# A change to a kernel

A Trainium2 kernel in raw Bass. Each change is traced through the code before it is run; then its result is given, and at the end why.

## The inputs

From the reference program:

~~~python
D_MODEL = 1024
BATCH = 1
SEQ = 1024
DEPTH = 2
CTX_LEN = 256
GRID_W = 64
D_BRANCH = D_MODEL // 2
N_EVEN = (DEPTH + 1) // 2
N_ODD = DEPTH // 2
POOL_WINDOWS = (2, 4, 8, 16)
POOL_GROUP = D_BRANCH // len(POOL_WINDOWS)
SHORT_CONV_W = 3
RWKV_HEAD = 64
RWKV_HEADS = D_BRANCH // RWKV_HEAD
D_DECAY_LORA = 32
D_AAA_LORA = 32
D_GATE_LORA = 96
CONF_CONV_W = 31
EVEN_IN = 6 * D_BRANCH
ODD_IN = 8 * D_BRANCH
NORM_EPS = 1e-6
LNX_EPS = 64e-5
CONF_LN_EPS = 1e-5
_first_inputs = first_inputs
_narrow_inputs = first_inputs
DEPTH_2 = 1
N_ATT_HEADS = 8
ATT_HEAD_DIM = 64
ATT_WIDTH = N_ATT_HEADS * ATT_HEAD_DIM
KV_LATENT = 128
IDX_HEADS = 4
IDX_DIM = 64
TOPK_MAX = 256
Q_BLOCK = 128
N_MLP_GROUPS = 8
MLP_GROUP_DIM = 64
MLP_WIDTH = N_MLP_GROUPS * MLP_GROUP_DIM
CHUNK = 128
MIX_WIDTH = ATT_WIDTH + MLP_WIDTH
D_FF = 2816
DEEPNORM_ALPHA = float((2 * DEPTH_2) ** 0.25)
DEEPNORM_BETA = float((8 * DEPTH_2) ** -0.25)
LN_EPS = 1e-5
_first_inputs_2 = second_inputs
def setup_inputs(seed=0):
    out = dict(first_inputs(seed))
    for name, value in second_inputs(seed + 1).items():
        if name != "x":
            out[name + "_2"] = value
    return out
def setup_inputs(seed=0):
    import zlib
    import numpy as np
    out = dict(_drawn_inputs(seed))
    spreads = {}
    factors = {'kv_norm_g_2': 2.745}
    for name, (base, spread) in spreads.items():
        noise = np.random.default_rng([zlib.crc32(name.encode()), seed]).standard_normal(out[name].shape)
        drawn = base * np.exp(spread * noise) if base else spread * noise
        out[name] = __import__('jax').numpy.asarray(drawn.astype(out[name].dtype))
    for name, factor in factors.items():
        out[name] = (out[name] * factor).astype(out[name].dtype)
    return out
~~~

## The kernel

This version passes the check below. Parts that the changes do not touch are left out, as marked.

~~~python
from contextlib import ExitStack, contextmanager
import itertools
import concourse.bass as bass
import numpy as np
from concourse import mybir
P = 128
D = 1024
KD = D // P
SEQ = 1024
CTX = 256
T = SEQ + CTX
DB = 512
JB = DB // P
LINE = 64
PAD_T = SEQ + 2 + CTX
# ... lines 16 to 27 left out
HALF = 64
# ... lines 29 to 42 left out
        self.base = 0
# ... lines 44 to 63 left out
def program(nc, A):
# ... lines 65 to 69 left out
    dram = lambda name, shape: nc.dram_tensor(name, shape, fp32)
# ... lines 71 to 73 left out
    scan_in = dram("scan_in", [8, JB, P, PAD_T])
# ... lines 75 to 79 left out
    S_R, S_K, S_V, S_KK, S_LD0, S_A0, S_LD1, S_A1 = range(8)
    with root:
        def sb(ctx, name, shape):
            return ctx.enter_context(nc.sbuf_tensor(name, shape, fp32))
        def sem(name):
            return Sem(nc, root, name)
        def two_views(ctx, name, shape, dtypes=(fp32, fp32r)):
            at = -(-nc.sbuf_base // 32) * 32
            first = ctx.enter_context(nc.sbuf_tensor(name, shape, dtypes[0]))
            return first, nc.alloc_sbuf_tensor_at(name + "_again", shape, dtypes[1], offset=at)
        PS = root.enter_context(nc.psum_tensor("PS", [P, 8 * 512], fp32))
        def bank(b, n=512, at=0):
            return PS[:, b * 512 + at:b * 512 + at + n]
# ... lines 93 to 100 left out
        def v(name, j=0, n=1):
            return vec[:, VCOL[name] + j:VCOL[name] + j + n]
        dve_step, act_step, pool_step = sem("dve_step"), sem("act_step"), sem("pool_step")
# ... lines 104 to 108 left out
        stored = [sem(f"stored{s}") for s in range(2)]
        w_high = [sem(f"w_high{s}") for s in range(2)]
        w_low = [sem(f"w_low{s}") for s in range(2)]
        parts_ready = sem("parts_ready")
        high_ready = sem("high_ready")
# ... lines 114 to 123 left out
            def _(pool):
                for q in credited:
                    pool.sem_inc(q.h, 1)
                    q.base += 1
                for e, i in EPS.items():
                    nc.gpsimd.memset(epsc[:, i:i + 1], e).then_inc(pool_step.h, 1)
                nc.gpsimd.memset(avg[:, :], 1.0 / D).then_inc(pool_step.h, 1)
        pool_step.base += 5
        STAT_BANKS = (6, 7, 2)
        squared, summed, totalled = sem("squared"), sem("summed"), sem("totalled")
        class Totals:
# ... lines 135 to 145 left out
            def square(self, act, gi, n):
                t, w = self.span(gi)
                i = gi * KD + n
                if i >= 2:
                    used, at = divmod(i - 2, KD)
                    if at == KD - 1:
                        act.wait_ge(totalled.h, totalled.base + sum(len(q) for q in self.groups[:used + 1]))
                    else:
                        act.wait_ge(summed.h, summed.base + used * (KD - 1) + at + 1)
                nc.scalar.activation(self.tile(gi, n), xT[:, n, t:t + w], ACT.Square).then_inc(squared.h, 1)
            def add(self, dve, gi, n):
                t, w = self.span(gi)
                acc = self.acc[:, t:t + w]
                if self.squares:
                    dve.wait_ge(squared.h, squared.base + gi * KD + n + 1)
                if n == 0:
                    nc.vector.tensor_copy(acc, self.tile(gi, 0)).then_inc(summed.h, 1)
                else:
                    dve.wait_ge(summed.h, summed.base + gi * (KD - 1) + n)
                    nc.vector.tensor_tensor(acc, acc, self.tile(gi, n), ALU.add).then_inc(summed.h, 1)
            def reduce(self, pe, gi):
                n = KD - 1
                t0, _ = self.span(gi)
                pe.wait_ge(summed.h, summed.base + (gi + 1) * n)
# ... lines 170 to 172 left out
                if self.squares:
                    pe.wait_ge(squared.h, squared.base + (gi + 1) * KD)
                for c in self.groups[gi]:
                    t, w = self.chunks[c]
                    nc.tensor.matmul(bank(STAT_BANKS[c], w), avg[:, :], self.tile(gi, n)[:, t - t0:t - t0 + w], start=False,
                                     stop=True).then_inc(totalled.h, 1)
# ... lines 179 to 187 left out
        class Parts:
            def __init__(self, ctx, name, kt, width):
                self.high = ctx.enter_context(nc.sbuf_tensor(f"{name}_high", [P, kt, width], fp32r))
                self.low = ctx.enter_context(nc.sbuf_tensor(f"{name}_low", [P, kt, width], fp32r))
        def high_part(out, x):
            return nc.scalar.activation(out, x, ACT.Copy)
        def low_part(out, x, high):
            return nc.vector.tensor_tensor(out, x, high.bitcast(fp32), ALU.subtract)
        class Weights:
            def __init__(self, ctx, name, kt):
                self.raw, self.raw_rest = two_views(ctx, f"{name}_raw", [P, 2, kt, P])
                self.high = ctx.enter_context(nc.sbuf_tensor(f"{name}_wh", [P, 2, kt, P], fp32r))
# ... lines 200 to 203 left out
            def cut_high(self, act, n, s, kt=None):
                act.wait_ge(w_loaded[s].h, w_loaded[s].base + n * 16 + 16)
                act.wait_ge(tile_done[s].h, tile_done[s].base + n)
                high_part(self.high[:, s, 0:kt], self.raw[:, s, 0:kt]).then_inc(w_high[s].h, 1)
            def cut_low(self, dve, n, s, kt=None):
                dve.wait_ge(w_high[s].h, w_high[s].base + n + 1)
                low_part(self.low[:, s, 0:kt], self.raw[:, s, 0:kt], self.high[:, s, 0:kt]).then_inc(w_low[s].h, 1)
# ... lines 211 to 236 left out
        rstd_ready, scaled, var_summed = sem("rstd_ready"), sem("scaled"), sem("var_summed")
        VAR_BANKS = (2, 5)
        class Cut:
# ... lines 240 to 255 left out
            def on_act(self, act, cs):
                for c in cs:
                    t, w = self.chunks[c]
                    for k in range(self.kt):
                        self.await_rows(act, c, k)
                        high_part(self.parts.high[:, k, t:t + w], self.src[:, k, t:t + w]).then_inc(high_ready.h, 1)
            def on_dve(self, dve, cs):
                for c in cs:
                    t, w = self.chunks[c]
                    for k in range(self.kt):
                        dve.wait_ge(high_ready.h, high_ready.base + self.count(c, k))
                        low_part(self.parts.low[:, k, t:t + w], self.src[:, k, t:t + w],
                                 self.parts.high[:, k, t:t + w]).then_inc(parts_ready.h, 1)
# ... lines 269 to 286 left out
        class Norm(Cut):
# ... lines 288 to 383 left out
            def invert(self, dve, c):
# ... lines 385 to 387 left out
                nc.vector.reciprocal(rstd, rstd).then_inc(rstd_ready.h, 1)
            def scale(self, dve, c, ks):
# ... lines 390 to 393 left out
                for k in ks:
                    nc.vector.scalar_tensor_tensor(self.t(c, k), xT[:, k, t:t + w], self.gain(k, c), self.std[:, c, 0:w],
                                                   ALU.mult, ALU.mult).then_inc(scaled.h, 1)
# ... lines 397 to 404 left out
            def on_act(self, act):
                for c, (t, w) in enumerate(self.chunks):
# ... lines 407 to 409 left out
                    for k in range(KD):
                        act.wait_ge(scaled.h, self.at(scaled) + self.count(c, k))
# ... lines 412 to 416 left out
                        ins.then_inc(high_ready.h, 1)
# ... lines 418 to 420 left out
            def low(self, dve, c, k):
                t, w = self.chunks[c]
                dve.wait_ge(high_ready.h, high_ready.base + self.count(c, k))
# ... lines 424 to 429 left out
                ins.then_inc(parts_ready.h, 1)
# ... lines 431 to 446 left out
            def early_act(self, act, i, total):
# ... lines 448 to 452 left out
                elif i == 9:
                    act.wait_ge(totalled.h, total + 1)
                    self.root(act, 0)
            def early_dve(self, dve, i, total):
                if self.centre and i == 8:
                    dve.wait_ge(totalled.h, total + 1)
# ... lines 459 to 467 left out
            def on_pool(self, pool):
                if not self.in_place or self.bias is None:
                    return
                for c, (t, w) in enumerate(self.chunks):
                    for k in range(KD):
                        pool.wait_ge(parts_ready.h, parts_ready.base + self.count(c, k))
                        x = xT[:, k, t:t + w]
                        nc.gpsimd.tensor_scalar(x, x, self.bias(k, c), None, ALU.add).then_inc(pool_step.h, 1)
            def await_bias(self, dve, k):
                if self.in_place and self.bias is not None:
                    dve.wait_ge(pool_step.h, pool_step.base + self.count(len(self.chunks) - 1, k))
# ... lines 479 to 485 left out
        def combine_stage(name, ring, w_dram, rhs, chunks, groups, update, squares, norm, primed, following, cut=Cut):
            items = [(gi, m) for gi in range(len(groups)) for m in range(KD)]
            n_items = len(items)
            with ExitStack() as ctx:
# ... lines 490 to 493 left out
                with nc.Block(name) as block:
                    @block.sync
                    def _(sp):
                        for i, (gi, m) in enumerate(items):
                            if i >= 2 or not primed:
                                ring.load(sp, i // 2, i % 2, w_dram[m])
                            if i == 1:
                                head.on_sp(sp)
                        load_following(ring, sp, n_items, following)
                    @block.scalar
                    def _(act):
                        def finish(i):
                            gi, m = items[i]
                            if squares:
                                act.wait_ge(evacuated[i % 2].h, evacuated[i % 2].base + i // 2 + 1)
                                totals.square(act, gi, m)
                        steps = in_turn(n_items, lambda i: ring.cut_high(act, i // 2, i % 2), finish, primed, following)
                        head.lead_act(act)
                        next(steps)
                        head.on_act(act, [0])
                        for i, _ in enumerate(steps):
                            if i == 1:
                                head.on_act(act, range(1, len(chunks)))
                            norm.early_act(act, i, totalled.base)
# ... lines 518 to 540 left out
                    def _(pe):
# ... lines 542 to 546 left out
                        for i, (gi, m) in enumerate(items):
# ... lines 548 to 550 left out
                            for c in groups[gi]:
                                t, w = chunks[c]
                                def ready(k):
                                    pe.wait_ge(parts_ready.h, parts_ready.base + head.count(c, k))
# ... lines 555 to 572 left out
        def deepnorm_update(m, t, w, at, alpha=ALPHA):
            x = xT[:, m, t:t + w]
            return nc.vector.scalar_tensor_tensor(x, x, alpha, PS[:, at:at + w], ALU.mult, ALU.add)
        def in_e_stage(ring, parts, head, following):
# ... lines 577 to 601 left out
            with ExitStack() as ctx:
# ... lines 603 to 614 left out
                with nc.Block("in_e") as block:
                    @block.sync
                    def _(sp):
# ... lines 618 to 621 left out
                        for m in range(n_tiles + 3):
# ... lines 623 to 628 left out
                            if m == 3:
                                sp.wait_ge(parts_ready.h, all_cut)
# ... lines 631 to 639 left out
                    def _(pool):
                        nc.gpsimd.memset(pad[:, :], 0.0).then_inc(pool_step.h, 1)
                    @block.tensor
                    def _(pe):
                        def product(m, c):
# ... lines 645 to 650 left out
                            def ready(k):
                                pe.wait_ge(parts_ready.h, parts_ready.base + head.count(c, k))
# ... lines 653 to 680 left out
                    def _(act):
# ... lines 682 to 704 left out
                        act.wait_ge(parts_ready.h, all_cut)
# ... lines 706 to 712 left out
                    def _(dve):
# ... lines 714 to 723 left out
                        def finish(m):
# ... lines 725 to 729 left out
                            if q == U:
                                if i == 0:
                                    dve.wait_ge(pool_step.h, pool_step.base + 1)
# ... lines 733 to 790 left out
                        dve.wait_ge(parts_ready.h, all_cut)
# ... lines 792 to 816 left out
            pool_step.base += 1
# ... lines 818 to 823 left out
        def mix_stage(u_first):
            NH = 2 * JB
            COPIES = 64 + NH
            KK_W = -(-PAD_T // 3)
            KK_CHUNKS = [(c * KK_W, min(KK_W, PAD_T - c * KK_W)) for c in range(3)]
# ... lines 829 to 853 stand in the diff
                    return (zin[:, 1, 0:SEQ], sq[:, 0, 0:SEQ], sq[:, 2, 0:SEQ], u_first[:, 2, 0:SEQ])[j]
                def zv(j):
# ... lines 856 to 861 stand in the diff
                side = (kk_items(0) + two_items("gate", 0) + kk_items(1) + two_items("gate", 1) + kk_items(2)
                        + two_items("gate", 2) + two_items("bonus", 0) + kk_items(3) + two_items("gate", 3)
                        + two_items("bonus", 1) + two_items("bonus", 2) + two_items("bonus", 3))
                side_at = {item: n for n, item in enumerate(side)}
                def side_bank(n, w):
                    return bank(4 + n % 4, w)
                def side_chunk(kind, c):
                    return (KK_CHUNKS if kind == "kk" else MAIN_CHUNKS)[c]
                def row_end(kind, j):
                    return side_at[kind, j, 2 if kind == "kk" else 1] + 1
# ... lines 872 to 880 stand in the diff
                lo_stored = [sem(f"mx_lo_stored{k}").h for k in range(4)]
                LOUT = (S_LD0, S_LD1, S_A0, S_A1)
                with nc.Block("mix") as block:
                    @block.sync
                    def _(sp):
                        def load_row(to, which, j):
                            sp.dma_start(to, scan_in[which, j][:, 0:SEQ]).then_inc(rv_in[j].h, 16)
                        def store_rates(j):
                            for n in range(2):
                                sp.wait_ge(M["pair_ready"], 12 * j + 10 + 2 * n)
                                for d in range(2):
                                    sp.dma_start(scan_in[LOUT[2 * n + d], j], lout[:, (j % 2) * 4 + 2 * n + d, :])\
# ... lines 893 to 899 stand in the diff
                        def store_bonus(j):
                            sp.wait_ge(M["side_used"], row_end("bonus", j))
                            sp.dma_start(bonus_o[j], zv(j)).then_inc(bon_stored[j % 2].h, 16)
                        sp.dma_start(low1[:, :, :], A["low1"]).then_inc(loaded.h, 16)
# ... lines 904 to 914 stand in the diff
                            sp.wait_ge(q.h, q.base)
                        sp.dma_start(gz[:, 0], gate_in[0]).then_inc(gz_in[0][0].h, 16)
# ... lines 917 to 922 left out
                        sp.wait_ge(M["kk_summed"], JB)
# ... lines 924 to 937 left out
                        store_gate(3)
                        store_bonus(1)
# ... lines 940 to 952 stand in the diff
                            act.wait_ge(u_in[j].h, u_in[j].base + 16)
                            for n in range(3):
                                mu = (3 + n) * 4 + j
                                nc.scalar.activation(um[:, n, j, :], u_row(j)[:, 1:PAD_T + 1], ACT.Copy,
                                                     scale=mu_rest[:, mu:mu + 1]).then_inc(M["rested"], 1)
                        def square(j):
                            act.wait_ge(k_in[j].h, 16)
                            if j >= 3:
                                act.wait_ge(M["kk_summed"], j - 2)
                            nc.scalar.activation(sq[:, j % 3, :], zk[:, j, :], ACT.Square, scale=v("k_k", j))\
                                .then_inc(M["kk_squared"], 1)
                        def pair(i):
                            j, n, c = pairs[i]
                            t, w = PAD_CHUNKS[c]
                            act.wait_ge(M["pair_done"], 2 * i + 2)
                            if j >= 2 and c == 0:
                                act.wait_ge(lo_stored[j % 2 * 2 + n], 32 * (j // 2))
                                act.wait_ge(bon_made.h, bon_made.base + j - 1)
                            for d in range(2):
                                nc.scalar.activation(lout[:, (j % 2) * 4 + 2 * n + d, t:t + w], bank(2 * n + d, w), ACT.Sigmoid,
                                                     bias=v(("w0", "a0")[n], d * 4 + j)).then_inc(M["pair_ready"], 1)
                        def bonus_part(j):
# ... lines 975 to 977 left out
                            if j >= 2:
                                act.wait_ge(M["side_done"], row_end("bonus", j - 2))
# ... lines 980 to 984 left out
                        rest(2)
                        square(1)
# ... lines 987 to 996 stand in the diff
                                .then_inc(M["hid_g_ready"], 1)
                        for j in range(JB):
                            for i in range(6 * j, 6 * j + 6):
                                pair(i)
# ... lines 1001 to 1003 left out
                    def _(dve):
# ... lines 1005 to 1007 left out
                        for j in range(JB):
# ... lines 1009 to 1011 left out
                            nc.vector.tensor_tensor(nb[:, j % 2, :], u_row(j)[:, 0:PAD_T], u_row(j)[:, 2:PAD_T + 2], ALU.add)\
                                .then_inc(M["nb_ready"], 1)
                            dve.wait_ge(M["nb_ready"], j + 1)
                            for n in range(3):
                                mu = (3 + n) * 4 + j
                                o = um[:, n, j, :]
# ... lines 1018 to 1029 stand in the diff
                            dve.wait_ge(rv_in[j].h, 32)
                            link(nc.vector.scalar_tensor_tensor(x, lout[:, j % 2 * 4 + 2, 0:SEQ], v("k_a", j), x, ALU.mult,
                                                                ALU.add))
                            link(nc.vector.tensor_tensor(x, x, zk[:, j, 0:SEQ], ALU.mult))
# ... lines 1034 to 1045 stand in the diff
                                    ins = nc.vector.tensor_tensor(x, x, side_bank(n, w), ALU.mult)
                                ins.then_inc(M["side_used"], 1)
                        def gated_rows(j):
# ... lines 1049 to 1054 left out
                        scaled_rows("kk", 0)
                        gated_rows(0)
                        scaled_rows("kk", 1)
                        bonus(0)
                        gated_rows(1)
                        scaled_rows("kk", 2)
# ... lines 1061 to 1063 left out
                        scaled_rows("kk", 3)
# ... lines 1065 to 1072 left out
                    def _(pe):
                        def low_rank(j):
                            pe.wait_ge(M["mixed"], 3 * j + 3)
                            for c, (t, w) in enumerate(PAD_CHUNKS):
                                for n in range(2):
                                    lo = HALF * n
                                    last = nc.tensor.matmul(PS[lo:lo + HALF, t:t + w], low1[:, j, lo:lo + HALF],
                                                            um[:, n, j, t:t + w], start=j == 0, stop=j == JB - 1,
# ... lines 1081 to 1083 left out
                            for c, (t, w) in enumerate(MAIN_CHUNKS):
                                last = nc.tensor.matmul(bank(HID_GATE_BANKS[c])[0:96], low1_g[:, j, :],
                                                        um[:, 2, j, t:t + w], start=j == 0, stop=j == JB - 1,
# ... lines 1087 to 1089 left out
                        def squares_summed(j):
                            pe.wait_ge(M["kk_squared"], j + 1)
                            for c, t in enumerate(KK_FROM):
                                at, end = 32 * c, min(32 * c + 32, COPIES)
                                last = nc.tensor.matmul(bank(KK_BANK, KK_W)[at:end], heads_in[:, j, at:end],
                                                        sq[:, j % 3, t:t + KK_W], start=j == 0, stop=j == JB - 1,
                                                        skip_group_check=True)
                            last.then_inc(M["kk_summed"], 1)
                        def pair(i):
                            j, n, c = pairs[i]
# ... lines 1100 to 1109 stand in the diff
                            t, w = side_chunk(kind, c)
                            if n >= 4:
# ... lines 1112 to 1118 stand in the diff
                            else:
                                pe.wait_ge(bon_made.h, bon_made.base + j + 1)
                                ins = nc.tensor.matmul(side_bank(n, w), head_ones[:, :], bon(j)[:, t:t + w], start=True, stop=True)
                            ins.then_inc(M["side_done"], 1)
# ... lines 1123 to 1148 stand in the diff
                q.base += 16
            for q in gz_stored + bon_stored:
                q.base += 16 * (JB // 2)
            for q in (bon_part, bon_made):
                q.base += JB
        def scan_stage():
# ... lines 1155 to 1168 left out
            with ExitStack() as ctx:
# ... lines 1170 to 1199 left out
                scan_stored, scan_in_sem = stored[0], slot_in[0]
# ... lines 1201 to 1215 left out
                with nc.Block("scan") as block:
# ... lines 1217 to 1253 left out
                    def _(dve):
                        link = Link(dve, dve_step)
                        r, k_, vv, kk, ld, aa = range(6)
                        def decays(g, p, ds):
                            if g == 0:
                                dve.wait_ge(reset_in.h, reset_in.base + 16)
                                dve.wait_ge(pool_step.h, pool_step.base + 1)
# ... lines 1261 to 1290 left out
                        def operands(g, p):
                            if g:
                                dve.wait_ge(scan_in_sem.h, g * LOADS + scan_in_sem.base)
                            else:
                                dve.wait_ge(pool_step.h, pool_step.base + 4)
# ... lines 1296 to 1408 left out
                    def _(act):
# ... lines 1410 to 1425 left out
                        def identities():
                            act.wait_ge(loaded.h, loaded.base + 16)
                            act.wait_ge(pool_step.h, pool_step.base + 2)
# ... lines 1429 to 1494 left out
                    def _(pool):
# ... lines 1496 to 1504 left out
                        for n, x in enumerate((plog[:, :, :, :, :, :], LMB[:, :, :, :], LMK[:, :, :, :], ST[:, :, :, :])):
                            nc.gpsimd.memset(x, 0.0).then_inc(pool_step.h, 1)
# ... lines 1507 to 1676 left out
        def rwkv_out_stage(yT, ring, following):
            OF, OB, BON, GZ = range(4)
            NH = 2 * JB
# ... lines 1680 to 1683 left out
            with ExitStack() as ctx:
# ... lines 1685 to 1690 left out
                heads_in = sb(ctx, "ro_heads_in", [P, JB, NH])
                heads_out = sb(ctx, "ro_heads_out", [NH, JB, P])
                heads_in_place = sem("ro_heads")
                with nc.Block("rwkv_out") as block:
                    @block.sync
                    def _(sp):
                        for j in range(JB):
                            for n in (OF, OB):
                                sp.dma_start(tin[:, j, n], scan_out[n][:, j]).then_inc(row_in[j].h, 16)
                            if j == 0:
                                sp.dma_start(head_ones[:, :], A["head_ones"]).then_inc(heads_in_place.h, 16)
                                sp.dma_start(heads_in[:, :, :], A["heads_in"]).then_inc(heads_in_place.h, 16)
                                sp.dma_start(heads_out[:, :, :], A["heads_out"]).then_inc(heads_in_place.h, 16)
                        load_following(ring, sp, 0, following)
                        for j in range(JB):
                            for n, src in ((BON, bonus_o[j]), (GZ, gate_o[j])):
                                sp.dma_start(tin[:, j, n], src).then_inc(side_in[j // 2].h, 16)
                        sp.dma_start(yT[:, JB:2 * JB, :], conf_out[:].rearrange("j p t -> p j t")).then_inc(loaded.h, 16)
                    @block.tensor
                    def _(pe):
# ... lines 1711 to 1718 left out
                        def squares_summed(j):
                            pe.wait_ge(rows_kept.h, rows_kept.base + 2 * j + 2)
                            for c, (t, w) in enumerate(MAIN_CHUNKS):
                                last = nc.tensor.matmul(bank(4 + c)[0:NH], heads_in[:, j, :], sq[:, j % 2, t:t + w],
                                                        start=j == 0, stop=j == JB - 1, skip_group_check=True)
                            last.then_inc(heads_summed.h, 1)
# ... lines 1725 to 1738 left out
                    def _(dve):
# ... lines 1740 to 1749 left out
                        for c, (t, w) in enumerate(MAIN_CHUNKS):
                            dve.wait_ge(std_done.h, std_done.base + c + 1)
                            nc.vector.reciprocal(rstd[:, t:t + w], rstd[:, t:t + w]).then_inc(rstd_ready.h, 1)
# ... lines 1753 to 1764 left out
                    def _(act):
                        for j in range(JB):
                            act.wait_ge(rows_centred.h, rows_centred.base + j + 1)
                            rows = PS[:, j % 2 * 1024:j % 2 * 1024 + SEQ]
                            if j >= 2:
                                act.wait_ge(heads_summed.h, heads_summed.base + j - 1)
                            nc.scalar.activation(sq[:, j % 2], rows, ACT.Square).then_inc(rows_kept.h, 1)
                            nc.scalar.activation(o[:, j], rows, ACT.Copy, scale=v("lnx_g", j)).then_inc(rows_kept.h, 1)
                        for m in range(2):
                            ring.cut_high(act, 0, m)
                        act.wait_ge(heads_summed.h, heads_summed.base + JB)
                        for c, (t, w) in enumerate(MAIN_CHUNKS):
                            nc.scalar.activation(rstd[:, t:t + w], bank(4 + c)[0:NH], ACT.Sqrt, scale=1.0 / 64,
                                                 bias=eps_col(64e-5)[0:NH]).then_inc(std_done.h, 1)
                        act.wait_ge(loaded.h, loaded.base + 16)
# ... lines 1780 to 1798 left out
        def in_o_stage(ring, parts, head, u_first):
# ... lines 1800 to 1817 left out
            with ExitStack() as ctx:
# ... lines 1819 to 1826 left out
                with nc.Block("in_o") as block:
                    @block.sync
                    def _(sp):
                        for m in range(2, n_tiles):
                            ring.load(sp, m // 2, m % 2, A["in_o"][tiles[m][0]])
                        for m, (tile, kind, j) in enumerate(tiles):
                            if kind == "plain" and j < U_AHEAD:
                                sp.wait_ge(stored[m % 2].h, stored[m % 2].base + 16 * (stores_ahead(m) + 1))
                                sp.dma_start(u_first[:, j], u_pad[j]).then_inc(landed[j].h, 16)
                    @block.gpsimd
                    def _(pool):
                        nc.gpsimd.memset(zpad[:, :, 0:1], 0.0)
                        nc.gpsimd.memset(zpad[:, :, SEQ + 1:SEQ + 3], 0.0)
                        nc.gpsimd.memset(zpad[:, :, PAD_T + 1:PAD_T + 2], 0.0).then_inc(pool_step.h, 1)
# ... lines 1841 to 2606 left out
        def mixer_stage(mT, ring, head, following):
            NQ, NH = SEQ // P, 8
# ... lines 2609 to 2634 left out
            with ExitStack() as mixer:
# ... lines 2636 to 2729 left out
                        def _(pool):
                            head.on_pool(pool)
# ... lines 2732 to 2970 left out
                def heads_out(j):
# ... lines 2972 to 3016 left out
                    def _(sp):
                        sp.dma_start(causal[:, P:2 * P], A["later"]).then_inc(S["a_loaded"], 16)
                        sp.dma_start(xT[0:NH, 4:6, SEQ:T], A["heads_out"].rearrange("h (k j) t -> h k (j t)", k=2))\
                            .then_inc(S["a_loaded"], 16)
                        sp.wait_ge(S["a_keys"], NH // 2)
                        load_following(ring, sp, 0, following)
# ... lines 3023 to 3105 left out
                    def _(pool):
                        nc.gpsimd.memset(causal[:, 0:P], 0.0)
                        nc.gpsimd.memset(one_row[:, :], 1.0).then_inc(S["a_filled"], 1)
# ... lines 3109 to 3277 left out
                    def _(sp):
                        def load_ada(n):
                            ks = slice(n * pair_k, (n + 1) * pair_k)
                            sp.dma_start(ada[:, ks], A["ada_first"][:, ks]).then_inc(ada_in[n].h, 16)
                        sp.dma_start(vec[:, :], A["vecs"]).then_inc(consts_in.h, 16)
                        sp.dma_start(xT[:, :, SEQ:T], A["ctx"]).then_inc(ctx_in.h, 16)
                        for n in range(PIECES):
                            ks = slice(n * pair_k, (n + 1) * pair_k)
                            sp.dma_start(xT[:, ks, 0:SEQ], A["x"][:, ks]).then_inc(x_in[n].h, 16)
                        load_ada(0)
                        load_ada(1)
                        sp.dma_start(ident[:, :], A["ident"]).then_inc(ident_in.h, 16)
                        for m in range(2):
                            ring.load(sp, 0, m, first_tiles[m])
                        load_ada(2)
                        load_ada(3)
                    @block.scalar
                    def _(act):
                        act.wait_ge(consts_in.h, consts_in.base + 16)
                        nc.scalar.activation(cs[:, :, :], vec[:, VCOL["c"]:VCOL["c"] + 2 * KD].rearrange("p (w k) -> p w k", w=2),
                                             ACT.Silu).then_inc(act_step.h, 1)
                        act.wait_ge(ctx_in.h, ctx_in.base + 16)
                        for n in range(KD):
                            if n % pair_k == 0:
                                act.wait_ge(x_in[n // pair_k].h, x_in[n // pair_k].base + 16)
                            totals.square(act, 0, n)
                        for m in range(2):
                            ring.cut_high(act, 0, m)
                        act.wait_ge(totalled.h, totalled.base + len(ALL_CHUNKS))
                        norm.lead_act(act)
                        act.wait_ge(rows_made.h, rows_made.base + 1)
                        nc.scalar.activation(mod_rows[:, :], bank(ROWS_BANK), ACT.Copy).then_inc(rows_kept.h, 1)
# ... lines 3310 to 3410 left out
    before = (i[:, None] < i[None, :])
# ... lines 3412 to 3416 left out
    for at in (0, 32, 64):
# ... lines 3418 to 3422 left out
    both = lambda m: np.concatenate([m, m.T]) * 1.0
# ... lines 3424 to 3484 left out
    A = {n: nc.dram_tensor("in_" + n, x.shape, fp32, kind="ExternalInput").ap() for n, x in a.items()}
# ... lines 3486 to 3490 left out
~~~

## The check

Each version is built for the chip and then run in the instruction-level simulator with its race detector on. The run must end, and the outputs must be finite and agree with the reference within bounds. A version can fail by a data race, a semaphore race, a deadlock, NaN or inf, wrong values, a read of memory that it has not written, or a refusal by the build. The simulator fills memory that was never written with NaN and refuses most reads of bytes that still belong to an earlier tile.

## Change 1, to the kernel above

~~~diff
--- before.py
+++ after.py
@@ -829,25 +829,26 @@
             KK_FROM = [min(t, PAD_T - KK_W) for t, w in KK_CHUNKS]
             HID_GATE_BANKS, KK_BANK = (3, 7), 6
             with ExitStack() as ctx:
-                um = sb(ctx, "um", [P, 3, JB, PAD_T])
+                um, um_r = two_views(ctx, "um", [P, 3, JB, PAD_T])
                 zin = sb(ctx, "zin", [P, 2, PAD_T + 2])
                 nb = sb(ctx, "nb", [P, 2, PAD_T])
                 zk = sb(ctx, "mx_k", [P, JB, PAD_T])
                 sq = sb(ctx, "kk_sq", [P, 3, PAD_T])
-                nrm = sb(ctx, "kk_norm", [COPIES, KK_W])
-                hid = sb(ctx, "hid", [P, PAD_T])
+                nrm, nrm_rest = two_views(ctx, "kk_norm", [COPIES, KK_W])
+                nrm_high = ctx.enter_context(nc.sbuf_tensor("kk_norm_high", [COPIES, KK_W], fp32r))
                 hid_g = sb(ctx, "hid_g", [96, SEQ])
                 gz = sb(ctx, "gz", [P, JB, SEQ])
                 bonus_at = sb(ctx, "bonus_at", [P, JB])
                 head_ones = sb(ctx, "head_ones", [P, P])
                 low1 = sb(ctx, "low1", [P, JB, P])
                 low1_g = sb(ctx, "low1_g", [P, JB, 96])
-                low2 = sb(ctx, "low2", [P, DB])
                 low2_g = sb(ctx, "low2_g", [96, DB])
                 heads_in = sb(ctx, "heads_in", [P, JB, COPIES])
-                heads_out = sb(ctx, "heads_out", [COPIES, JB, P])
+                heads_out, heads_out_r = two_views(ctx, "heads_out", [COPIES, JB, P])
+                low2_high = ctx.enter_context(nc.sbuf_tensor("low2_high", [P, 4, DB], fp32r))
+                low2_raw, low2_rest = two_views(ctx, "low2", [P, 4, DB])
                 lout = um[:, 0:2].rearrange("p n j t -> p (n j) t")
-                kkr = um[:, 2]
+                hid, kkr = um_r[:, 2, 0:2], um[:, 2, 2:4]
                 def u_row(j):
                     return u_first[:, j] if j < U_AHEAD else zin[:, 0]
                 def zr(j):
@@ -856,6 +857,9 @@
                     return (zin[:, 0, 0:SEQ], sq[:, 1, 0:SEQ], u_first[:, 0, 0:SEQ], u_first[:, 1, 0:SEQ])[j]
                 def bon(j):
                     return nb[:, j % 2, 0:SEQ]
+                tanh = nb[0:HALF, 1, :]
+                low2_in, heads_in_in = summed, totalled
+                low2_cut, hid_cut = high_ready, parts_ready
                 pairs = [(j, n, c) for j in range(JB) for c in range(3) for n in range(2)]
                 kk_items = lambda j: [("kk", j, c) for c in range(3)]
                 two_items = lambda kind, j: [(kind, j, c) for c in range(2)]
@@ -872,9 +876,10 @@
                 k_in = [sem(f"mx_k_in{j}") for j in range(JB)]
                 rv_in = [sem(f"mx_rv_in{j}") for j in range(JB)]
                 names = ("placed", "rested", "nb_ready", "mixed", "low_done", "hid_ready", "hid_g_ready", "kk_squared",
-                         "kk_summed", "kk_root", "kk_inverse", "side_done", "side_used", "kk_stored", "pair_done",
+                         "kk_summed", "kk_root", "kk_inverse", "side_done", "side_used", "pair_done",
                          "pair_ready", "bonus_placed")
                 u_in, gz_stored, bon_stored = landed, slot_free, stored
+                kk_stored = (squared, scaled)
                 gz_in = [(slot_in[0], 16), (slot_in[1], 16), (landed[0], 32), (landed[1], 32)]
                 bon_part, bon_made = std_done, norm_done
                 M = {n: sem("mx_" + n).h for n in names}
@@ -893,7 +898,7 @@
                                         .then_inc(lo_stored[j % 2 * 2 + n], 16)
                         def store_kk(j):
                             sp.wait_ge(M["side_used"], row_end("kk", j))
-                            sp.dma_start(scan_in[S_KK, j], kkr[:, j, :]).then_inc(M["kk_stored"], 16)
+                            sp.dma_start(scan_in[S_KK, j], kkr[:, j % 2, :]).then_inc(kk_stored[j % 2].h, 16)
                         def store_gate(j):
                             sp.wait_ge(M["side_used"], row_end("gate", j))
                             sp.dma_start(gate_o[j], gz[:, j]).then_inc(gz_stored[j % 2].h, 16)
@@ -904,11 +909,15 @@
                         sp.dma_start(low1_g[:, :, :], A["low1_g"]).then_inc(loaded.h, 16)
                         sp.dma_start(zk[:, 0], scan_in[S_K, 0]).then_inc(k_in[0].h, 16)
                         sp.dma_start(zin[:, 0], u_pad[3]).then_inc(u_in[3].h, 16)
-                        sp.dma_start(heads_in[:, :, :], A["heads_in_3"]).then_inc(M["placed"], 16)
+                        sp.dma_start(heads_in[:, :, :], A["heads_in_3"]).then_inc(heads_in_in.h, 16)
                         for j in range(1, JB):
                             sp.dma_start(zk[:, j], scan_in[S_K, j]).then_inc(k_in[j].h, 16)
                         sp.dma_start(heads_out[:, :, :], A["heads_out_3"]).then_inc(M["placed"], 16)
-                        sp.dma_start(low2[:, :], A["low2"]).then_inc(M["placed"], 16)
+                        sp.wait_ge(pool_step.h, pool_step.base + 1)
+                        by_rank = A["low2"].rearrange("(n d r) m -> d r n m", n=2, d=2)
+                        for d in range(2):
+                            for at in (32 * d, HALF + 32 * d):
+                                sp.dma_start(low2_raw[at:at + 32, d::2, :], by_rank[d]).then_inc(low2_in.h, 16)
                         sp.dma_start(low2_g[:, :], A["low2_g"]).then_inc(M["placed"], 16)
                         sp.dma_start(head_ones[:, :], A["head_ones"]).then_inc(M["placed"], 16)
                         for q in stored:
@@ -940,13 +949,21 @@
                         store_rates(3)
                         for j in (2, 3):
                             store_bonus(j)
-                        sp.wait_ge(M["kk_stored"], 16 * JB)
+                        for q in kk_stored:
+                            sp.wait_ge(q.h, q.base + 16 * (JB // 2))
                         for q in lo_stored:
                             sp.wait_ge(q, 32 * JB // 2)
                         for q in gz_stored:
                             sp.wait_ge(q.h, q.base + 16 * (JB // 2))
                         for q in bon_stored:
                             sp.wait_ge(q.h, q.base + 16)
+                    @block.gpsimd
+                    def _(pool):
+                        for q in stored:
+                            pool.wait_ge(q.h, q.base)
+                        nc.gpsimd.memset(low2_raw[:, :, :], 0.0).then_inc(pool_step.h, 1)
+                        pool.wait_ge(M["placed"], 48)
+                        nc.gpsimd.tensor_copy(heads_out_r[:, :, :], heads_out[:, :, :]).then_inc(pool_step.h, 1)
                     @block.scalar
                     def _(act):
                         def rest(j):
@@ -987,10 +1004,13 @@
                         rest(3)
                         square(2)
                         square(3)
+                        act.wait_ge(low2_in.h, low2_in.base + 64)
+                        high_part(low2_high[:, :, :], low2_raw[:, :, :]).then_inc(low2_cut.h, 1)
                         act.wait_ge(M["kk_summed"], JB)
                         nc.scalar.activation(nrm[:, :], bank(KK_BANK, KK_W)[0:COPIES], ACT.Sqrt).then_inc(M["kk_root"], 1)
                         act.wait_ge(M["low_done"], 2)
-                        nc.scalar.activation(hid[0:HALF, :], PS[0:HALF, 0:PAD_T], ACT.Tanh).then_inc(M["hid_ready"], 1)
+                        for out in (tanh, hid[0:HALF, 0, :]):
+                            nc.scalar.activation(out, PS[0:HALF, 0:PAD_T], ACT.Tanh).then_inc(M["hid_ready"], 1)
                         for c, (t, w) in enumerate(MAIN_CHUNKS):
                             act.wait_ge(M["low_done"], 3 + c)
                             nc.scalar.activation(hid_g[:, t:t + w], bank(HID_GATE_BANKS[c])[0:96], ACT.Sigmoid)\
@@ -1018,12 +1038,19 @@
                                 dve.wait_ge(M["rested"], 3 * j + n + 1)
                                 nc.vector.scalar_tensor_tensor(o, nb[:, j % 2, :], mu_half[:, mu:mu + 1], o, ALU.mult,
                                                                ALU.add).then_inc(M["mixed"], 1)
+                        dve.wait_ge(low2_cut.h, low2_cut.base + 1)
+                        low_part(low2_rest[:, :, :], low2_raw[:, :, :], low2_high[:, :, :]).then_inc(hid_cut.h, 1)
                         dve.wait_ge(M["kk_root"], 1)
                         nc.vector.tensor_scalar(nrm[:, :], nrm[:, :], 1e-12, None, ALU.max).then_inc(M["kk_root"], 1)
                         dve.wait_ge(M["kk_root"], 2)
-                        nc.vector.reciprocal(nrm[:, :], nrm[:, :]).then_inc(M["kk_inverse"], 1)
+                        link(nc.vector.reciprocal(nrm[:, :], nrm[:, :]))
+                        link(nc.vector.tensor_copy(nrm_high[:, :], nrm[:, :]))
+                        low_part(nrm_rest[:, :], nrm[:, :], nrm_high[:, :]).then_inc(M["kk_inverse"], 1)
                         dve.wait_ge(M["low_done"], 2)
-                        nc.vector.tensor_copy(hid[HALF:P, :], PS[HALF:P, 0:PAD_T]).then_inc(M["hid_ready"], 1)
+                        link(nc.vector.tensor_copy(hid[HALF:P, 1, :], PS[HALF:P, 0:PAD_T]))
+                        low_part(hid[0:HALF, 1, :], PS[HALF:P, 0:PAD_T], hid[HALF:P, 1, :]).then_inc(hid_cut.h, 1)
+                        dve.wait_ge(M["hid_ready"], 2)
+                        low_part(hid[HALF:P, 0, :], tanh, hid[0:HALF, 0, :]).then_inc(hid_cut.h, 1)
                         def bonus(j):
                             x = bon(j)
                             dve.wait_ge(bon_part.h, bon_part.base + j + 1)
@@ -1034,12 +1061,15 @@
                             nc.vector.scalar_tensor_tensor(x, x, v("r_k", j), zr(j), ALU.mult, ALU.mult)\
                                 .then_inc(bon_made.h, 1)
                         def scaled_rows(kind, j):
+                            if kind == "kk" and j >= 2:
+                                q = kk_stored[j % 2]
+                                dve.wait_ge(q.h, q.base + 16)
                             for c in range(3 if kind == "kk" else 2):
                                 n = side_at[kind, j, c]
                                 t, w = side_chunk(kind, c)
                                 dve.wait_ge(M["side_done"], n + 1)
                                 if kind == "kk":
-                                    ins = nc.vector.scalar_tensor_tensor(kkr[:, j, t:t + w], zk[:, j, t:t + w], v("k_k", j),
+                                    ins = nc.vector.scalar_tensor_tensor(kkr[:, j % 2, t:t + w], zk[:, j, t:t + w], v("k_k", j),
                                                                          side_bank(n, w), ALU.mult, ALU.mult)
                                 else:
                                     x = (gz[:, j] if kind == "gate" else zv(j))[:, t:t + w]
@@ -1100,10 +1130,10 @@
                             t, w = PAD_CHUNKS[c]
                             if i >= 2:
                                 pe.wait_ge(M["pair_ready"], 2 * i - 2)
-                            for d in range(2):
-                                at = 64 * n + 32 * d
-                                nc.tensor.matmul(bank(2 * n + d, w), low2[at:at + 32, j * P:j * P + P],
-                                                 hid[at:at + 32, t:t + w], start=True, stop=True)\
+                            for q in (2 * n, 2 * n + 1):
+                                x = hid[:, n, t:t + w]
+                                nc.tensor.matmul(bank(q, w), low2_high[:, q, j * P:j * P + P], x, start=True, stop=False)
+                                nc.tensor.matmul(bank(q, w), low2_rest[:, q, j * P:j * P + P], x, start=False, stop=True)\
                                     .then_inc(M["pair_done"], 1)
                         def side_product(kind, j, c):
                             n = side_at[kind, j, c]
@@ -1112,7 +1142,9 @@
                                 pe.wait_ge(M["side_used"], n - 3)
                             if kind == "kk":
                                 at = slice(32 * c, 32 * c + NH)
-                                ins = nc.tensor.matmul(side_bank(n, w), heads_out[at, j, :], nrm[at, KK_W - w:KK_W], start=True, stop=True)
+                                for x in (nrm_high, nrm_rest):
+                                    ins = nc.tensor.matmul(side_bank(n, w), heads_out_r[at, j, :], x[at, KK_W - w:KK_W],
+                                                           start=x is nrm_high, stop=x is nrm_rest)
                             elif kind == "gate":
                                 ins = nc.tensor.matmul(side_bank(n, w), low2_g[:, j * P:j * P + P], hid_g[:, t:t + w],
                                                        start=True, stop=True)
@@ -1123,26 +1155,36 @@
                         pe.wait_ge(loaded.h, loaded.base + 32)
                         low_rank(0)
                         low_rank(1)
-                        pe.wait_ge(M["placed"], 80)
+                        pe.wait_ge(heads_in_in.h, heads_in_in.base + 16)
                         squares_summed(0)
+                        squares_summed(1)
                         low_rank(2)
-                        squares_summed(1)
                         squares_summed(2)
                         squares_summed(3)
                         low_rank(3)
+                        pe.wait_ge(M["placed"], 48)
+                        pe.wait_ge(pool_step.h, pool_step.base + 2)
                         pe.wait_ge(M["kk_inverse"], 1)
                         for c in range(2):
                             side_product("kk", 0, c)
-                        pe.wait_ge(M["hid_ready"], 2)
+                        pe.wait_ge(hid_cut.h, hid_cut.base + 3)
                         pair(0)
                         side_product("kk", 0, 2)
+                        pair(1)
                         pe.wait_ge(M["hid_g_ready"], 2)
                         for n, item in enumerate(side[3:]):
-                            i = n + 1
+                            i = n + 2
                             if i < len(pairs):
                                 pair(i)
                             side_product(*item)
             loaded.base += 32
+            pool_step.base += 2
+            low2_in.base += 64
+            for q in kk_stored:
+                q.base += 16 * (JB // 2)
+            heads_in_in.base += 16
+            low2_cut.base += 1
+            hid_cut.base += 3
             for n, q in enumerate(u_in):
                 q.base += 32 if n < 2 else 16
             for q in slot_in:
~~~

### Trace

1. Hunks in order.
   - Buffers: `um` gains the fp32r view `um_r`. `hid` becomes `um_r[:, 2, 0:2]` and `kkr` shrinks to `um[:, 2, 2:4]`. `nrm` and `heads_out` gain second views. `nrm_high`, `low2_high`, `low2_raw`/`low2_rest` [P, 4, DB] are new.
   - Aliases: `tanh = nb[0:HALF, 1, :]`; semaphores `summed`, `totalled`, `high_ready`, `parts_ready` are reused, and `squared`, `scaled` count the kk stores.
   - SP: `heads_in` gets its own semaphore, low2 arrives in four DMAs after a Pool memset, and `placed` now totals 48.
   - Pool: a new block zeroes `low2_raw` and rounds `heads_out` in place.
   - ACT: `low2_high` cut, and two tanh writes.
   - DVE: low parts of low2, nrm and hid; `scaled_rows` waits for a kk store.
   - PE: pair uses K = 128 with two matmuls per bank (banks 0 to 3); kk uses two matmuls; `squares_summed(1)` moves; `pair(1)` moves ahead of the `hid_g_ready` wait.
   - Tail: base updates.

2. Does `hid` overwrite `um[:, 2, 0]` or `um[:, 2, 1]` while still needed? Their readers are the gate matmuls of `low_rank(0)` and `low_rank(1)`. The writers wait `low_done` 2, raised in `low_rank(3)`. The Trainium skill's TensorE page says MATMULs start and complete in program order, so the readers are done. `kkr` lies on rows 2 and 3 and is written only after `side_done`, which follows all of `low_rank(3)`. Both close.

3. `tanh` sits on nb row 1. Its last mixing reader is j = 3, counted by `mixed` 12, and `low_rank(3)` waits 3*3+3 = 12 before `low_done`. The first later writer would be `bonus_part(1)`, whose position is left out. If it follows a `pair`, `pair_done` orders it behind `hid_cut`. The printed lines show no conflict.

4. Layout of low2. For d = 0 the DMAs fill partitions 0:32 and 64:96 of q = 0, 2; for d = 1 partitions 32:64 and 96:128 of q = 1, 3. The rest is zero from the memset. `hid[:, 0]` holds high in 0:64 and low in 64:128; `hid[:, 1]` the reverse. Each q therefore sums w*(high+low) over 32 ranks, with `low2_high` and then `low2_rest` accumulated in one bank. The arithmetic is right. Every partition of `hid` is written: ACT 0:64 of slot 0, DVE 64:128 of slot 0, DVE both halves of slot 1.

5. Operand legality: the low part of slot 1 reads PSUM 64:128 and SBUF 64:128 and writes 0:64, so there is only one PSUM tensor input. The low part of slot 0 has both SBUF inputs starting at partition 0. Pool touches only SBUF. In `low_part(nrm_rest, nrm, nrm_high)` input and output coincide element by element, after two `link`s. No refusal is visible.

6. Semaphores.
   - `low2_in`: four DMAs of 16, waited at 64.
   - `heads_in_in`: 16, waited at 16.
   - `placed`: `heads_out`, `low2_g` and `head_ones` give 48.
   - `hid_cut`: low2, slot 1 and slot 0 give 3, all from DVE.
   - `hid_ready`: two ACT writes, DVE waits 2.
   - `kk_stored`: each gets two stores, and the wait at 16 for j = 2 or 3 sees only the first, because the second depends on the row written after it.

   Base additions 64, 16, 1, 3, 32 and pool 2 match.

7. Can SP and Pool block each other? Pool waits only for old `stored` values, memsets, then waits `placed` 48. SP waits pool_step+1, raised by that memset, then issues the rest. There is no cycle. `squares_summed(1)` ahead of `low_rank(2)` needs only `square(1)`, which stands after `rest(2)` on ACT and waits `k_in[1]`. No cycle is visible there.

8. Space. `hid` (5128 bytes) and the old low2 (2048) go; `nrm_high` (1712) and two of 8192 come, a growth of 10920 bytes per partition. The resident allocations are partly left out, so the total cannot be formed. `low1` also moves down by 3416 bytes, and whether an in_o store still reads there is left out.

9. PE tail. The new order is: wait `hid_cut` 3, `pair(0)`, `side_product("kk", 0, 2)`, `pair(1)`, then `pe.wait_ge(M["hid_g_ready"], 2)`.
   - `pairs` runs n innermost, so pair 0 is (0, 0, 0) with banks 0 and 1, and pair 1 is (0, 1, 0) with `q in (2, 3)`: banks 2 and 3.
   - Bank 2 held columns 1024:1282 of the low-rank sums. Its readers are ACT's tanh writes (`hid_ready` 2) and DVE's copy and low part, all behind `hid_cut` 3. That closes.
   - Bank 3 is `HID_GATE_BANKS[0]` from `(3, 7), 6`. `low_rank` accumulates the gate hidden rows there, and ACT reads `bank(HID_GATE_BANKS[c])[0:96]` through the Sigmoid that increments `hid_g_ready`.

10. Does anything else order that Sigmoid before the bank 3 matmuls of `pair(1)`?
    - ACT issues both tanh writes, then waits `low_done` 3, then runs the Sigmoid for c = 0. The last ACT increment that PE depends on, through DVE, is `hid_ready` 2, which precedes the Sigmoid.
    - In `pair`, `if i >= 2` skips the `pair_ready` wait for i = 1.
    - The kk item has n = 2, so `if n >= 4` skips its wait.
    - `kk_inverse` comes from DVE after an ACT Sqrt that is earlier still.

    No path leads from the Sigmoid to `pair(1)`. Before the change the loop's first trip, i = n + 1 = 1, ran `pair(1)` after the `hid_g_ready` wait; now i starts at 2 and `pair(1)` stands ahead of it.

11. Consequence: PE writes all partitions of bank 3 with `start=True` while ACT may still be reading partitions 0:96 of it. The Trainium skill's PSUM page says TensorE writing and ScalarE reading one bank × quadrant together is a collision that the hardware does not arbitrate. If PE won, `hid_g` would take pair products. DVE's low part will often give ACT time to finish, but timing is not an order, and the race detector looks for order.

12. Remaining places: bank 7 is first rewritten by side item n = 3, after the `hid_g_ready` wait, and bank 6 by n = 2, after `kk_inverse`. Both hold. The only definite fault is bank 3, missing its order on every schedule; space and the left-out in_o stores are lesser doubts. The forecast is a data race between the q = 3 matmuls of `pair(1)` and the gate Sigmoid's PSUM read.

Verdict before the run: it fails with a data race (chance of passing: 5 in 100).

### Result

The version failed with a data race.

~~~text
PsumBankConflict: PSUM bank conflict (core 0): PE WRITE(PS) and the earlier Activation READ(PS) both use PSUM bank 3, partitions 0-31, and nothing orders them: the earlier instruction is Activation instruction #312 and engine PE is only synchronized with Activation instructions through #311.
Prior Instruction I-6997 : ACT Activation wait:S[mx_low_done]>=3 out=[dt.float32@hid_g_set:[[1024, 96], [1, 512]]] in=[dt.float32@PS_set+1536:[[4096, 96], [1, 512]], 0, 1, 0] func=ActivationFunctionType.Sigmoid  update:S[mx_hid_g_ready]++1
Current Instruction I-7322 :  PE Matmult out=[dt.float32@PS_set+1536:[[4096, 128], [1, 512]]] in=[dt.float32r@um_again_6858_set+11538:[[15384, 128], [1, 512]], dt.float32r@low2_high_set+1536:[[2048, 128], [1, 128]]] start_tensor_calc=True stop_tensor_calc=False tile_size=(128, 128) tile_position=(0, 0) 
~~~

## Trying a fix

Step 10 already found this fault. Activation instruction #312 is its gate Sigmoid (`mx_low_done` >= 3), and I-7322 is the q = 3 product of its `pair(1)`, in bank 3, partitions 0-31. The repair must put `hid_g_ready` 2 before `pair(1)`; moving that call keeps the new lead.

~~~diff
--- before.py
+++ after.py
@@ -1171,6 +1171,6 @@
                         pair(0)
                         side_product("kk", 0, 2)
+                        pe.wait_ge(M["hid_g_ready"], 2)
                         pair(1)
-                        pe.wait_ge(M["hid_g_ready"], 2)
                         for n, item in enumerate(side[3:]):
                             i = n + 2
~~~

Both Sigmoids now finish before `pair(1)` writes bank 3. They need only `low_done`, raised in `low_rank(3)`, and ACT instructions that precede `pair`, so the earlier wait closes no cycle. No count and no space total changes. The loop still starts at i = 2, one pair further ahead than before; its waits on stores lie partly in left-out lines. A second fault that this message hid is the main doubt. Chance of passing: 84 in 100.

The patched version passed the check.

The run confirms that the earlier wait cures the bank 3 conflict and that no second fault shows in the check; the patched version was not run on a chip. "The repair must put `hid_g_ready` 2 before `pair(1)`" is too strong: count 1 suffices there, since ACT runs c = 0, bank 3, first. The loop's first gate item rewrites bank 7, so the second Sigmoid must be known complete ahead of it: by count 2, or by the `pair_ready` wait of `pair(2)`, whose increments come from later ACT instructions. Count 2 ahead of `pair(1)` also orders it after the bank 7 Sigmoid, which it does not need. The lead of one pair stays.

## Why change 1 failed

The deciding rule is that of the Trainium skill's PSUM page: a TensorE write and a ScalarE read of one bank × quadrant may not overlap, and the hardware does not arbitrate. Before the change, the wait for both Sigmoids stood ahead of every trip of the loop, and so ahead of `pair(1)`. A chip would be harmed when the two overlap, by a collision error and bad `hid_g`, or when the product lands before the Sigmoid reads, by bad `hid_g`; neither timing was run.

The trace in hindsight. Steps 9 and 10 decided it, and the message names the same missing order. The growth of 10920 bytes and the 3416 shift of `low1` in step 8 recount from the bare tensor sizes; if every tensor starts on a multiple of 32 bytes, as the rounding in `two_views` suggests, they are 10912 and 3424. Step 3 on `bonus_part(1)` and step 8 on total space and the in_o stores rested on left-out lines. The patched version still has both conditions and passed, so space sufficed and the simulator saw no race there. Step 11's remark that DVE often gives ACT time is a guess, not run.

To carry over. When a product is moved ahead of a semaphore wait in the PE queue, list every PSUM bank × quadrant it writes and find, for the last read or write there by each other engine, the wait, direct or through a third engine, that still covers it.
